# A change to a kernel

A Trainium2 kernel in raw Bass. Each change is traced through the code before it is run; then its result is given, and at the end why.

## The inputs

From the reference program:

~~~python
D_MODEL = 1024
BATCH = 1
SEQ = 1024
DEPTH = 1
DEC_BATCH = 1
DEC_SEQ = 32
PAST_LEN = 128
CHUNK = 64
Q_BLOCK = 128
T_BLOCK = 256
N_MEM = 256
EPS = 1e-6
NEG_INF = -1e30
MLA_HEADS = 8
MLA_Q_LORA = 384
MLA_KV_LORA = 256
MLA_NOPE = 64
MLA_ROPE = 32
MLA_V = 64
ROPE_THETA = 10000.0
MLA_SCALE = (MLA_NOPE + MLA_ROPE) ** -0.5
DIFF_HEADS = 8
DIFF_DH = 32
DIFF_V = 2 * DIFF_DH
DIFF_SCALE = DIFF_DH ** -0.5
MEM_HEADS = 4
MEM_DH = 128
MEM_SCALE = MEM_DH ** -0.5
PEER_HEADS = 8
PEER_NKEYS = 128
PEER_EXPERTS = PEER_NKEYS * PEER_NKEYS
PEER_DKEY = 256
PEER_HALF = PEER_DKEY // 2
PEER_TOPK = 16
BR_A = MLA_HEADS * MLA_V
BR_B = DIFF_HEADS * DIFF_V
BR_M = MEM_HEADS * MEM_DH
IN_SIZES = (MLA_Q_LORA, MLA_KV_LORA, MLA_ROPE, DIFF_HEADS * 2 * DIFF_DH, DIFF_HEADS * 2 * DIFF_DH, BR_B, BR_M)
IN_WIDTH = MLA_Q_LORA + MLA_KV_LORA + MLA_ROPE + 3 * DIFF_HEADS * 2 * DIFF_DH + BR_M
kernel_name = "streaming_hybrid_mla_diffattn_peer_step"
~~~

The reference program's inputs, by name, type and shape:

~~~text
x_prompt: float32 [1, 1024, 1024]
x_sample: float32 [1, 32, 1024]
cache_mla_ckv: float32 [1, 1, 128, 256]
cache_mla_krope: float32 [1, 1, 128, 32]
cache_diff_k: float32 [1, 1, 128, 8, 64]
cache_diff_v: float32 [1, 1, 128, 8, 64]
cache_mem_k: float32 [1, 1, 256, 4, 128]
cache_mem_v: float32 [1, 1, 256, 4, 128]
mem_prompt: float32 [1, 256, 1024]
norm_mix: float32 [1, 1024]
w_in: float32 [1, 1024, 2720]
mla_q_norm: float32 [1, 384]
w_uq: float32 [1, 384, 768]
mla_kv_norm: float32 [1, 256]
w_uk: float32 [1, 256, 512]
w_uv: float32 [1, 256, 512]
diff_lq1: float32 [1, 32]
diff_lk1: float32 [1, 32]
diff_lq2: float32 [1, 32]
diff_lk2: float32 [1, 32]
diff_subln: float32 [1, 64]
norm_mem: float32 [1, 1024]
w_mem_kv: float32 [1, 1024, 1024]
w_br_a: float32 [1, 512, 1024]
w_br_b: float32 [1, 512, 1024]
w_br_m: float32 [1, 512, 1024]
w_gate: float32 [1, 1024, 3072]
b_gate: float32 [1, 3072]
w_o: float32 [1, 1024, 1024]
norm_ffn: float32 [1, 1024]
peer_wq: float32 [1, 1024, 2048]
peer_subkeys: float32 [1, 8, 2, 128, 128]
peer_u: float32 [1, 16384, 1024]
peer_v: float32 [1, 16384, 1024]
norm_final: float32 [1024]
~~~

## The kernel

This version passes the check below. Parts that the changes do not touch are left out, as marked.

~~~python
import itertools
import math
from contextlib import ExitStack
import numpy as np
import concourse.bass as bass
from concourse import mybir
F32 = mybir.dt.float32
I32 = mybir.dt.int32
U32 = mybir.dt.uint32
ALU = mybir.AluOpType
ACT = mybir.ActivationFunctionType
AX = mybir.AxisListType.X
P = 128
D = 1024
DC = D // P
SEQ, DEC, PAST = 1024, 32, 128
TOK = SEQ + DEC
TILES = -(-TOK // P)
ROWS = TILES * P
PAD_ROWS = ROWS + 2 * P
CACHE = ROWS
KEYS = ROWS + PAST
MEM = 256
EPS = 1e-6
HEADS = 8
NOPE, ROPE, VD = 64, 32, 64
QK = NOPE + ROPE
MASKED = QK + SEQ // P
Q_LORA, KV_LORA = 384, 256
BR = 512
DDH = 32
MEM_HEADS, MDH = 4, 128
MLA_SCALE = QK ** -0.5
DIFF_SCALE = DDH ** -0.5
MEM_SCALE = MDH ** -0.5
CHUNK = 64
TOPK = 16
KEY_TILES = SEQ // P
SAMPLE = KEY_TILES
SAMPLE_KEYS = PAST + DEC
LAM_INIT = 0.8 - 0.6
PAIRS = HEADS // 2
BRANCHES = 3
QUERY = 2 * P
LOWEST = -3.0e38
HIGHEST = 3.0e38
Z_CQ, Z_KV = 0, Q_LORA
Z_DQ = Q_LORA + KV_LORA + ROPE
Z_DK, Z_DV, Z_MQ = Z_DQ + BR, Z_DQ + 2 * BR, Z_DQ + 3 * BR
HALF_BR = BR // 2
A_CHUNKS = [(Z_CQ, Q_LORA), (Z_KV, KV_LORA + ROPE)]
A_CHUNKS += [(lo + HALF_BR * i, HALF_BR) for lo in (Z_DQ, Z_MQ, Z_DK, Z_DV) for i in range(2)]
class Span:
    def __init__(self, i, tiles, place):
        self.i, self.tiles, self.nt, self.place = i, list(tiles), len(tiles), place
        self.sample = SAMPLE in tiles
        self.prompt = self.nt - self.sample
        self.rows = [min(P, TOK - t * P) for t in tiles]
        self.lo, self.n, self.width = place * P, sum(self.rows), self.nt * P
        self.keys = (max(t for t in tiles if t < SAMPLE) + 1) * P
# ... lines 61 to 67 stand in the diff
          if name != "memory" or sp.i == 0]
AT = {stage: i for i, stage in enumerate(STAGES)}
def sums(counts):
    return [sum(counts[:i]) for i in range(len(counts))]
def slope(h):
    return 2.0 ** (-8.0 * (h + 1) / HEADS)
def reach(eng, sem, value, base=0):
    if value > 0:
        eng.wait_ge(sem, base + value)
class InputsOrder:
    def __init__(self, sp):
        nt = sp.nt
        wide = [("dq", b) for b in range(4)] + [("mq", b) for b in range(4)]
        for name in ("dk", "dv"):
            for half in range(2):
                for i in range(nt):
                    wide.append((name, 2 * i + half))
        narrow = [(name, i) for i in range(nt) for name in ("lat", "ups", "heads")]
        self.units = []
        for k in range(max(len(wide), len(narrow))):
            self.units += wide[k:k + 1] + narrow[k:k + 1]
        for i in range(nt):
            self.units.insert(self.units.index(("dv", 2 * i)), ("dkturn", i))
        mm = [(name, i) for i in range(nt) for name in ("cq", "kv")]
        turn = [("h", 2 * i + j) for i in range(nt) for j in range(2)]
        for name, i in self.units:
            if name == "ups":
                mm += [(part, i) for part in ("q0", "q1", "k", "v")]
            elif name in ("dq", "mq", "dk", "dv"):
                mm.append((name, i))
            elif name == "lat":
                turn += [("cqT", i), ("kvT", i)]
            elif name == "heads":
                turn += [("kT", 2 * i), ("kT", 2 * i + 1), ("qT", 2 * i), ("qT", 2 * i + 1)]
            else:
                turn.append(("dkT", i))
        self.mm = {key: n for n, key in enumerate(mm)}
        self.turn = {key: n for n, key in enumerate(turn)}
        self.on_dve = [key[0] in ("cq", "kv") for key in mm]
        self.taken = [sum(d == self.on_dve[n] for d in self.on_dve[:n + 1]) for n in range(len(mm))]
        self.by_act = len(mm) - sum(self.on_dve)
        self.by_dve = sum(self.on_dve)
        self.turns, self.mms = len(turn), len(mm)
        self.chunk_end = []
        for c in range(len(A_CHUNKS)):
            if c < 2:
                key = (("cq", "kv")[c], nt - 1)
            else:
                name, half = ("dq", "mq", "dk", "dv")[(c - 2) // 2], (c - 2) % 2
                key = (name, 2 * half + 1) if name in ("dq", "mq") else (name, 2 * (nt - 1) + half)
            self.chunk_end.append(self.mm[key])
class AttendOrder:
    BLOCKS = 4
    def __init__(self, sp):
        self.nt, self.jobs, self.slots = sp.nt, [], []
        for g in range(PAIRS):
            for kind, heads in (("mla", 2), ("diff", 2), ("mem", 1)):
                for u in range(heads):
                    for t in sp.tiles:
                        keys = MEM if kind == "mem" else (t + 1) * P if t < KEY_TILES else SAMPLE_KEYS
                        self.jobs.append((g, kind, u, t, keys, len(self.slots)))
                        self.slots += [kind] * (2 if kind == "diff" else 1)
        self.n = len(self.jobs) // PAIRS
        self.last = {k: max(i for i, j in enumerate(self.jobs[:self.n]) if j[1] == k) for k in ("mla", "diff", "mem")}
        self.o_groups = 1
        assert sp.nt <= self.BLOCKS
        self.turn, self.o_turn, self.turns = {}, {}, 0
        for j in range(len(self.jobs) + 2):
            if j < len(self.jobs):
                self.turn[j] = self.turns
                self.turns += self.groups(j)
            if j % self.n == 1 and j > self.n:
                self.o_turn[j // self.n - 1] = self.turns
                self.turns += 3 * self.o_groups
        self.mixed = list(itertools.accumulate(int(j[1] == "diff") for j in self.jobs))
        self.shifted = list(itertools.accumulate(int(k == "diff") for k in self.slots))
        self.k_in = 48 if sp.sample else 16
        self.mems = 1 + sp.sample
    def groups(self, j):
        return -(-self.jobs[j][4] // (self.BLOCKS * P))
    def slots_of(self, j):
        return 2 if self.jobs[j][1] == "diff" else 1
# ... lines 150 to 152 left out
D_UNITS = (DC // 2) * UNITS
O_WIDTH = {"mla": VD, "diff": VD, "mem": MDH}
# ... lines 155 to 166 left out
GROUP = [(at, t, h) for at, t in enumerate(ORDER) for h in range(2 if t == SAMPLE else HEADS)]
FIRST = [next(n for n, g in enumerate(GROUP) if g[0] == at) for at in range(TILES)] + [GROUPS_ALL]
H2_LOADED = [sum(64 if t == SAMPLE else 16 for t in ORDER[at % 2:at + 1:2]) for at in range(TILES)]
PIECES = [sum(64 if t == SAMPLE else 256 for t in ORDER[:at]) for at in range(TILES + 1)]
def span_of(t):
    return next(sp for sp in SPANS if t in sp.tiles)
def tile_end(at):
    return FIRST[at + 1] * TOPK - 1 + V_LAG
class Kernel:
# ... lines 176 to 180 left out
    def memory(self):
        nc = self.nc
        self.top = 0
        def sb(ctx, name, shape, dt=F32):
            n = math.prod(shape[1:])
            self.top += n
# ... lines 187 to 194 left out
        self.q_scale = keep("q_scale", [P, PAIRS])
        self.cs = keep("cs", [P, TILES, ROPE])
        self.g_q, self.g_kv = keep("g_q", [P, Q_LORA]), keep("g_kv", [P, KV_LORA])
        self.b_gate = keep("b_gate", [P, BRANCHES, DC])
        self.g_o, self.neg_lam = keep("g_o", [P, VD]), keep("neg_lam", [P, 1])
        self.lam_sum, self.lam_exp, self.subln = keep("lam_sum", [P, 2]), keep("lam_exp", [P, 2]), keep("subln", [P, VD])
        self.A, self.C, self.D, self.E, self.F = [], [], [], [], []
        with ExitStack() as ctx:
            self.A.append(self.inputs_memory(ctx, SPANS[0], sb))
            self.lam_in, self.lam_junk = sb(ctx, "lam_in", [P, 4, DDH]), sb(ctx, "lam_junk", [P, 2, DDH])
            self.B = self.memory_memory(ctx, sb)
            self.k_mask = self.B["subT"][0:KEY_TILES, :, :].rearrange("p b n -> p (b n)")[:, 0:KEYS]
            self.q_mask = self.B["memT"][0:KEY_TILES, :, :, :].rearrange("p k c n -> p (k c n)")[:, 0:ROWS]
        self.experts_memory(keep)
        for sp in SPANS:
            above_hT = 0
            if sp.i:
                above_hT = self.top + DC * sp.width
                with ExitStack() as ctx:
                    self.A.append(self.inputs_memory(ctx, sp, sb))
            with ExitStack() as outer:
                first = sb(outer, f"DF_w{sp.i}", [P, DC, 2 * P]), sb(outer, f"DF_w_br{sp.i}", [P, 4, 2 * P])
                with ExitStack() as ctx:
                    self.pad(ctx, f"C_over_hT{sp.i}", above_hT, sb)
                    self.C.append(self.attend_memory(ctx, sp, sb))
                    above_attend = self.top
                with ExitStack() as ctx:
                    h2T = sb(ctx, f"h2T{sp.i}", [P, DC, sp.n])
                    self.F.append(self.score_memory(ctx, sp, sb, first))
                with ExitStack() as ctx:
                    fits = 2 if above_hT - self.top >= 2 * sp.n else 0
                    gate = [sb(ctx, f"D_gate{sp.i}_{k}", [P, sp.n]) for k in range(fits)]
                    self.pad(ctx, f"D_over_hT{sp.i}", above_hT, sb)
                    hT = sb(ctx, f"D_hT{sp.i}", [P, DC, sp.n]) if sp.i else None
                    mergedT = sb(ctx, f"mergedT{sp.i}", [P, DC, sp.n])
                    with ExitStack() as inner:
                        self.D.append(self.merge_memory(inner, sp, sb, first, above_attend, hT, gate))
                    with ExitStack() as inner:
                        self.E.append(self.out_memory(inner, sp, sb))
                self.D[-1]["mergedT"], self.C[-1]["oT"] = mergedT, self.D[-1]["oT"]
                self.E[-1]["h2T"] = self.F[-1]["h2T"] = h2T
        def psum(name, cols):
            return self.ctx.enter_context(nc.psum_tensor(name, [P, cols], F32))
        self.ps_s = [psum(f"scores{i}", D) for i in range(2)]
        self.ps_t, self.ps_o, self.ps_y = psum("turn", 512), psum("o", 512), psum("y_sum", D)
        self.ps_m = [self.ps_s[i // 2][:, 512 * (i % 2):512 * (i % 2 + 1)] for i in range(4)]
        self.ps_2 = [self.ps_t[:, :], self.ps_o[:, :]]
    def leave(self, n):
        self.top -= n
    def pad(self, ctx, name, top, sb):
        if top > self.top:
            sb(ctx, name, [P, top - self.top])
    def inputs_memory(self, ctx, sp, sb):
        m, i, nt = {}, sp.i, sp.nt
        m["hT"] = sb(ctx, f"A_hT{i}", [P, DC, sp.width])
        m["w_uq"] = sb(ctx, f"A_w_uq{i}", [P, Q_LORA // P, HEADS * QK])
        m["w_uk"], m["w_uv"] = (sb(ctx, f"A_w_{n}{i}", [P, KV_LORA // P, BR]) for n in ("uk", "uv"))
        m["cq"] = [sb(ctx, f"A_cq{i}_{t}", [P, Q_LORA]) for t in range(nt)]
        m["kv"] = [sb(ctx, f"A_kv{i}_{t}", [P, KV_LORA + ROPE]) for t in range(nt)]
        m["krr"] = sb(ctx, f"A_krr{i}", [P, nt, ROPE])
        m["cqT"], m["kvT"] = sb(ctx, f"A_cqT{i}", [P, Q_LORA]), sb(ctx, f"A_kvT{i}", [P, KV_LORA])
        m["v_sb"] = sb(ctx, f"A_v_sb{i}", [P, BR])
        m["row"] = [sb(ctx, f"A_row{i}_{t}", [P, BR]) for t in range(nt)]
        m["dkT"] = sb(ctx, f"A_dkT{i}", [P, 4, P])
        sb(ctx, f"A_above_scores{i}", [P, (896, 3200, 5376, 5376)[4 - nt] if i else 1])
        m["ms"], m["root"], m["rs"] = (sb(ctx, f"A_{n}{i}", [P, 3 * nt]) for n in ("ms", "root", "rs"))
        m["w_in"] = [sb(ctx, f"A_w_in{i}_{k}", [P, DC, Q_LORA if k == 0 else KV_LORA + ROPE]) for k in range(2)]
        with ExitStack() as inner:
            m["g_mix"] = sb(inner, f"A_g_mix{i}", [P, D])
            m["xt"] = [sb(inner, f"A_xt{i}_{k}", [P, D]) for k in range(2)]
            m["xn"] = [sb(inner, f"A_xn{i}_{k}", [P, D]) for k in range(2)]
        m["flat"] = [sb(ctx, f"A_flat{i}_{k}", [P, 512]) for k in range(2)]
        m["q_sb"], m["k_sb"] = sb(ctx, f"A_q_sb{i}", [P, HEADS, QK]), sb(ctx, f"A_k_sb{i}", [P, HEADS, QK])
        m["kT"], m["qT"] = sb(ctx, f"A_kT{i}", [P, HEADS, P]), sb(ctx, f"A_qT{i}", [P, HEADS, P])
        m["rot"] = sb(ctx, f"A_rot{i}", [P, 4, HEADS, ROPE // 2])
        return m
    def memory_memory(self, ctx, sb):
        m = {}
        m["w_uk"], m["w_uv"] = self.A[0]["w_uk"], self.A[0]["w_uv"]
        for name, shape in (("w_kv", [P, DC, 2 * BR]),
                            ("g_mem", [P, D]), ("cmk", [P, 2, BR]), ("cdk", [P, BR]), ("ckv", [P, KV_LORA]), ("ckr", [P, ROPE]),
# ... lines 276 to 291 stand in the diff
        m["k_mem"], m["v_mem"] = sb(ctx, f"C_k_mem{i}", [P, 2, MEM]), sb(ctx, f"C_v_mem{i}", [P, 2, 2, P])
        top = max(sp.keys, MEM)
        m["probs"] = [sb(ctx, f"C_probs{i}_{k}", [P, top]) for k in range(6)]
        m["pT"] = [sb(ctx, f"C_pT{i}_{k}", [P, max(top, 2 * P)]) for k in range(2)]
        m["o"] = {k: sb(ctx, f"C_o_{k}{i}", [P, nt, P]) for k in ("mla", "diff", "mem")}
        m["o_sq"] = sb(ctx, f"C_o_sq{i}", [P, nt * 2, VD])
        m["o_ms"], m["o_root"], m["o_rs"] = (sb(ctx, f"C_{n}{i}", [P, 2 * nt]) for n in ("o_ms", "o_root", "o_rs"))
        for n in ("ntop", "sums", "inv", "coef"):
            m[n] = sb(ctx, f"C_{n}{i}", [P, 8])
        return m
    def merge_memory(self, ctx, sp, sb, first, above_attend, hT, gate):
        m, i = {}, sp.i
        m["w_gate"] = [first[0]] + [sb(ctx, f"D_w_gate{i}_{b}", [P, DC, 2 * P]) for b in range(1, BRANCHES)]
        m["w_br"] = [first[1]] + [sb(ctx, f"D_w_br{i}_{b}", [P, 4, 2 * P]) for b in range(1, BRANCHES)]
        m["gate"] = gate or [sb(ctx, f"D_gate{i}_{k}", [P, sp.n]) for k in range(2)]
        m["part"], m["acc"] = sb(ctx, f"D_part{i}", [P, sp.n]), [sb(ctx, f"D_acc{i}_{k}", [P, sp.n]) for k in range(2)]
        m["w_o_at"] = self.top
        m["w_o"] = [sb(ctx, f"DE_w_o{i}_{c}", [P, D]) for c in range(W_O_HEAD if sp.n <= W_O_EARLY else 0)]
        self.pad(ctx, f"D_below_oT{i}", above_attend, sb)
        m["oT"] = sb(ctx, f"CD_oT{i}", [P, BRANCHES * 4, sp.n])
        m["hT"] = hT or sb(ctx, f"D_hT{i}", [P, DC, sp.n])
        return m
    def out_memory(self, ctx, sp, sb):
        m, i = {}, sp.i
        head, at = self.D[i]["w_o"], self.D[i]["w_o_at"]
        m["w_o"] = head + [sb(ctx, f"E_w_o{i}_{c}", [P, D]) for c in range(len(head), DC)]
        m["g_ffn"] = sb(ctx, f"E_g_ffn{i}", [P, D])
        m["ms"], m["root"], m["rs"] = (sb(ctx, f"E_{n}{i}", [P, 2]) for n in ("ms", "root", "rs"))
        if head:
            assert self.top <= at, (self.top, at)
            self.pad(ctx, f"E_over_w_o{i}", at + len(head) * D, sb)
        for n in ("x1", "h2"):
            m[n] = [sb(ctx, f"E_{n}{i}_{k}", [P, D]) for k in range(2)]
        return m
    def score_memory(self, ctx, sp, sb, first):
        m, i = {}, sp.i
        m["w_q"] = [first[0], sb(ctx, f"F_w_q{i}_1", [P, DC, QUERY])]
        m["skT"] = [first[1][:, 0:2, 0:P], sb(ctx, f"F_skT{i}_1", [P, 2, P])]
        m["qT"] = [sb(ctx, f"F_qT{i}_{k}", [P, 2, sp.n]) for k in range(2)]
        m["sc"] = [sb(ctx, f"F_sc{i}_{k}", [P, sp.nt, QUERY]) for k in range(2)]
        return m
    def experts_memory(self, keep):
        self.u_rows = [keep(f"G_u_rows{i}", [P, D]) for i in range(SLOTS_G)]
        self.v_rows = [keep(f"G_v_rows{i}", [P, D]) for i in range(SLOTS_G)]
        self.h2 = [keep(f"G_h2_{i}", [P, D]) for i in range(2)]
        self.x1, self.g_fin = keep("G_x1", [P, D]), keep("G_g_fin", [P, D])
        self.zw = [keep(f"G_zw{i}", [P, 4 * QUADS * 32]) for i in range(2)]
        self.sc = [keep(f"G_sc{i}", [P, 2, P]) for i in range(2)]
        self.best1, self.pos1 = keep("G_best1", [P, 2, TOPK]), keep("G_pos1", [P, 2, TOPK], U32)
        self.pos1f = keep("G_pos1f", [P, 2, TOPK])
        work = keep("G_work", [P, 2 * TOPK, TOPK])
        self.cand, self.cand_rest, self.hot = work[:, 0:TOPK, :], work[:, TOPK:2 * TOPK, :], work
        self.rest = self.cand_rest.rearrange("p a b -> p (a b)").rearrange("p (j n) -> p j n", n=P)
        self.best, self.sel = keep("G_best", [P, TOPK]), keep("G_sel", [P, TOPK], U32)
        self.part, self.partf = keep("G_part", [P, 2, TOPK], U32), keep("G_partf", [P, 2, TOPK])
        self.key = keep("G_key", [P, 2, TOPK])
        self.nbest, self.esum, self.einv = keep("G_nbest", [P, 1]), keep("G_esum", [P, 1]), keep("G_einv", [P, 1])
        self.egate = keep("G_egate", [P, TOPK])
        self.idx = [keep(f"G_idx{i}", [P, BLOCK], I32) for i in range(2)]
        self.idxT = [keep(f"G_idxT{i}", [P, BLOCK], I32) for i in range(3)]
        self.gates = [keep(f"G_gates{i}", [P, TOPK]) for i in range(4)]
        self.dots = [keep(f"G_dots{i}", [P, TOPK]) for i in range(2)]
        self.gelus = [keep(f"G_gelus{i}", [P, TOPK]) for i in range(2)]
        self.weights = [keep(f"G_weights{i}", [P, BLOCK]) for i in range(2)]
        self.wT = [keep(f"G_wT{i}", [P, BLOCK]) for i in range(2)]
        self.ms, self.root, self.rs = keep("G_ms", [P, 1]), keep("G_root", [P, 1]), keep("G_rs", [P, 1])
    def semaphores(self):
        nc = self.nc
        def sem(name):
            return nc.alloc_semaphore(name=name)
        def two(name):
            return [sem(f"{name}{i}") for i in range(2)]
        self.q_scaled, self.masks_zeroed, self.masks_cut, self.masks_out = (
            sem(n) for n in ("q_scaled", "masks_zeroed", "masks_cut", "masks_out"))
        self.made, self.consts_in, self.later_in, self.opened = sem("made"), sem("consts_in"), sem("later_in"), sem("opened")
        self.pe_left, self.act_left, self.dve_left = sem("pe_left"), sem("act_left"), sem("dve_left")
        self.iota_done, self.dist_done, self.dist_cut, self.lam_summed, self.lam_exped = (
            sem(n) for n in ("iota_done", "dist_done", "dist_cut", "lam_summed", "lam_exped"))
        self.a_x, self.a_w, self.a_up, self.a_g = two("a_x"), two("a_w"), sem("a_up"), sem("a_g")
        self.a_squares, self.a_roots, self.a_normed = sem("a_squares"), sem("a_roots"), sem("a_normed")
# ... lines 372 to 384 left out
        self.c_weighed, self.c_taken = sem("c_weighed"), sem("c_taken")
# ... lines 386 to 388 left out
        self.e_w, self.e_g, self.e_x, self.e_out = [sem(f"e_w{c}") for c in range(DC)], sem("e_g"), two("e_x"), two("e_out")
# ... lines 390 to 404 left out
    def counts(self):
# ... lines 406 to 411 left out
        self.c_job0 = sums([len(o.jobs) for o in C_OF])
        self.c_mix0 = sums([o.mixed[-1] for o in C_OF])
        self.c_turn0 = sums([o.turns for o in C_OF])
        self.c_mla0 = sums([PAIRS * (16 + o.k_in) for o in C_OF])
        self.c_vmla0 = sums([PAIRS * o.k_in for o in C_OF])
        self.c_diff0 = sums([PAIRS * (16 + 2 * o.k_in) for o in C_OF])
        self.c_mem0 = sums([PAIRS * (16 + 32 * o.mems) for o in C_OF])
# ... lines 419 to 422 left out
    def ticks(self):
        out = []
        for sp in SPANS:
# ... lines 426 to 431 left out
            for j in C_OF[sp.i].jobs:
                out += [(sp.i, "attend", (0.8 if j[1] == "mem" else 1.2 if j[1] == "mla" else 1.6) + 0.0035 * j[4])] * 2
# ... lines 434 to 440 left out
        for sp in SPANS:
# ... lines 442 to 473 left out
        for sp in SPANS:
# ... lines 475 to 490 left out
    def pool(self, pool):
# ... lines 492 to 508 left out
        for u, top in ((1, P), (0, P // 2)):
            for g in range(PAIRS):
                pool.memset(self.q_scale[0:top, g:g + 1], -DIFF_SCALE / slope(2 * g + u)).then_inc(self.q_scaled, 1)
            pool.wait_ge(self.q_scaled, PAIRS * (2 - u))
# ... lines 513 to 568 left out
    def inputs_sp(self, eng, sp):
# ... lines 570 to 573 left out
        if i == 0:
# ... lines 575 to 580 left out
            eng.dma_start(self.b_gate[:, :, :], a["b_gate"].rearrange("p (b e) -> p b e", e=DC)).then_inc(self.later_in, 16)
# ... lines 582 to 598 left out
        for name, u in o.units:
# ... lines 600 to 606 left out
            elif name == "ups":
                taken(("v", u))
                eng.dma_start(s["vm"][own, :], m["v_sb"][:, :]).then_inc(self.a_v_out, 16)
            elif name == "heads":
                turned(("kT", 2 * u + 1))
                eng.dma_start(s["kT"].rearrange("c p n -> p c n")[0:QK, :, own], m["kT"][0:QK, :, :]).then_inc(self.a_k_out, 16)
# ... lines 613 to 643 left out
    def masks_stored(self, eng):
        s = self.s
        eng.wait_ge(self.masks_cut, 2 + KEY_TILES)
        for h in range(HEADS):
            eng.dma_start(s["kT"][h, QK:MASKED, :], self.k_mask).then_inc(self.masks_out, 16)
# ... lines 649 to 658 left out
    def inputs_pe(self, pe, sp):
# ... lines 660 to 664 left out
        def turn(key, blocks, top):
# ... lines 666 to 668 left out
            for b, src in enumerate(blocks):
                last = pe.transpose(self.ps_2[n % 2][0:top, b * P:(b + 1) * P], src, ident[:, :])
# ... lines 671 to 686 left out
        def tokens(t):
            return [m["hT"][:, c, t * P:(t + 1) * P] for c in range(DC)]
        def columns(c, lo, n):
            return [m["w_in"][c % 2][:, k, lo:lo + n] for k in range(DC)]
# ... lines 691 to 707 left out
        for name, u in o.units:
# ... lines 709 to 719 left out
            elif name == "heads":
                pe.wait_ge(self.a_heads, self.nt0[i] + u + 1)
                for key, buf in (("kT", m["k_sb"]), ("qT", m["q_sb"])):
                    for j in range(2):
                        turn((key, 2 * u + j), [buf[:, 4 * j + b, :] for b in range(4)], QK)
            elif name in ("dq", "mq"):
# ... lines 726 to 729 left out
                product((name, u), columns(c, lo, P), [m["hT"][:, k, :] for k in range(DC)])
# ... lines 731 to 742 left out
    def inputs_act(self, act, sp):
# ... lines 744 to 749 left out
        def copy(key, dst, width, top):
            n = o.turn[key]
            act.wait_ge(self.a_turned, self.a_turn0[i] + n + 1)
            src = self.ps_2[n % 2][0:top, 0:width]
# ... lines 754 to 773 left out
        for name, u in o.units:
# ... lines 775 to 777 left out
            elif name == "ups":
# ... lines 779 to 781 left out
                take(("k", u), m["k_sb"][:, :, 0:NOPE], BR)
                if u:
                    act.wait_ge(self.a_v_out, 16 * (done0 + u))
                take(("v", u), m["v_sb"][:, :], BR)
            elif name == "heads":
                for key, out in (("kT", self.a_k_out), ("qT", self.a_q_out)):
# ... lines 788 to 791 left out
            elif name in ("dq", "mq"):
# ... lines 793 to 795 left out
                if name == "dq" and i == 0 and u == 0:
                    act.wait_ge(self.q_scaled, 2 * PAIRS)
# ... lines 798 to 905 left out
    def memory_loads(self, eng):
        m, a = self.B, self.a
        two = "(m p) n -> p m n"
        eng.dma_start(m["mem"][:, :, :], a["mem_prompt"].rearrange(two, p=P)).then_inc(self.b_mem, 16)
# ... lines 910 to 916 left out
    def memory_sp(self, eng, sp):
# ... lines 918 to 925 left out
        eng.dma_start(s["vm"][cache, :], m["v_sb"][:, :]).then_inc(self.b_stored, 16)
        eng.wait_ge(self.b_turn_out, 14)
        eng.dma_start(s["kT"].rearrange("c p n -> p c n")[0:QK, :, cache], m["kT"][0:QK, :, :]).then_inc(self.b_stored, 16)
        eng.wait_ge(self.b_mm_out, 6)
        eng.dma_start(s["mk"].rearrange(two, p=P), m["mk"][:, :, :]).then_inc(self.b_stored, 16)
        eng.dma_start(s["mv"].rearrange(two, p=P), m["mv"][:, :, :]).then_inc(self.b_stored, 16)
# ... lines 932 to 936 left out
    def memory_pe(self, pe, sp):
# ... lines 938 to 940 left out
        def turn(blocks, top=P):
# ... lines 942 to 944 left out
            for b, src in enumerate(blocks):
                last = pe.transpose(self.ps_2[n % 2][0:top, b * P:(b + 1) * P], src, ident[:, :])
            last.then_inc(self.b_turned, 1)
            count["turn"] += 1
        def product(lhs, w, lo):
# ... lines 950 to 952 left out
            for c in range(len(lhs)):
                last = pe.matmul(self.ps_m[n % 4], lhs[c], w[:, c, lo:lo + BR], start=(c == 0), stop=(c == len(lhs) - 1))
# ... lines 955 to 975 left out
        for k in range(2):
            pe.wait_ge(self.b_turn_out, 10 + 2 * k)
            for j in range(2):
                product([m["memT"][:, k, c, :] for c in range(DC)], m["w_kv"], j * BR)
        for k in range(2):
            pe.wait_ge(self.b_mm_out, 3 + 2 * k)
            turn([m["mk"][:, k, h * P:(h + 1) * P] for h in range(4)])
        pe.drain().then_inc(self.pe_left, 1)
        yield
    def memory_act(self, act, sp):
# ... lines 986 to 992 left out
        def copy(dst, width, top=P):
            n = count[0]
            act.wait_ge(self.b_turned, n + 1)
            src = self.ps_2[n % 2][0:top, 0:width]
# ... lines 997 to 1007 left out
            for j in range(2):
                copy(m["memT"][:, k, 4 * j:4 * j + 4, :], 512)
        for j in range(2):
            copy(m["kT"][0:QK, 4 * j:4 * j + 4, :], 512, QK)
        for k in range(2):
            copy(m["mkT"][:, :, k * P:(k + 1) * P], 512)
        act.drain().then_inc(self.act_left, 1)
        yield
    def memory_dve(self, dve, sp):
        m = self.B
        self.enter(dve, 0, "memory")
        dve.wait_ge(self.b_mem, 32)
        for k in range(2):
            dve.tensor_tensor_reduce(out=m["mn"][:, k, :], in0=m["mem"][:, k, :], in1=m["mem"][:, k, :], scale=1.0 / D, scalar=EPS,
                                     op0=ALU.mult, op1=ALU.add, accum_out=m["ms"][:, k:k + 1])
        dve.drain().then_inc(self.b_squares, 1)
        dve.wait_ge(self.lam_exped, 1)
        dve.tensor_scalar(self.neg_lam[:, :], self.lam_exp[:, 1:2], self.lam_exp[:, 0:1], -LAM_INIT, ALU.subtract, ALU.add)
        dve.wait_ge(self.b_roots, 1)
        dve.reciprocal(m["rs"][:, :], m["root"][:, :])
        dve.drain()
        for k in range(2):
            dve.scalar_tensor_tensor(out=m["mn"][:, k, :], in0=m["mem"][:, k, :], scalar=m["rs"][:, k:k + 1], in1=m["g_mem"][:, :],
                                     op0=ALU.mult, op1=ALU.mult).then_inc(self.b_normed, 1)
        dve.wait_ge(self.b_mm, 1)
        dve.tensor_copy(m["k_sb"][:, :, 0:NOPE], self.ps_m[0].rearrange("p (h d) -> p h d", d=NOPE)).then_inc(self.b_mm_out, 1)
        dve.wait_ge(self.b_small, 64)
        dve.tensor_copy(m["k_sb"][:, :, NOPE:], m["ckr"][:, :].unsqueeze(1).to_broadcast([P, HEADS, ROPE]))
        dve.drain().then_inc(self.b_keys, 1)
        for n, dst in enumerate((m["v_sb"][:, :], m["mk"][:, 0, :], m["mv"][:, 0, :], m["mk"][:, 1, :], m["mv"][:, 1, :])):
            dve.wait_ge(self.b_mm, n + 2)
            dve.tensor_copy(dst, self.ps_m[(n + 1) % 4]).then_inc(self.b_mm_out, 1)
        dve.drain().then_inc(self.dve_left, 1)
        yield
    def banks(self, sp):
        if sp.i:
            return [self.ps_t[:, :]], [self.ps_o[:, :]]
        return [self.ps_t[:, :], self.ps_y[:, 0:512]], [self.ps_o[:, :], self.ps_y[:, 512:D]]
    def load_keys(self, eng, sp, buf, top, src, c, signal):
        parts = [(0, 0, sp.keys)] + [(sp.keys, CACHE, PAST), (sp.keys + PAST, SEQ, DEC)] * sp.sample
        for lo, src_lo, n in parts:
            eng.dma_start(buf[0:top, lo:lo + n], src[c, :, src_lo:src_lo + n]).then_inc(signal, 16)
    def load_values(self, eng, sp, buf, rows, cache, g, signal):
        cols = slice(g * P, (g + 1) * P)
        eng.dma_start(buf[:, 0:sp.keys // P, :], rows[0:sp.keys, :].rearrange("(t p) n -> p t n", p=P)[:, :, cols]).then_inc(signal, 16)
        if sp.sample:
            eng.dma_start(buf[:, sp.keys // P, :], cache[:, cols]).then_inc(signal, 16)
            eng.dma_start(buf[0:DEC, sp.keys // P + 1, :], rows[SEQ:TOK, cols]).then_inc(signal, 16)
    def load_mla(self, eng, sp, g, u):
        m, s = self.C[sp.i], self.s
        eng.dma_start(m["q_mla"][u][0:MASKED, :], s["qT"][2 * g + u, :, sp.cols]).then_inc(self.c_mla[u], 16)
        self.load_keys(eng, sp, m["k_mla"][u], MASKED, s["kT"], 2 * g + u, self.c_mla[u])
    def attend_sp(self, eng, sp):
        m, o, a, s, i = self.C[sp.i], C_OF[sp.i], self.a, self.s, sp.i
        self.open_stage(eng, i, "attend")
        def scored(g, u):
            j = g * o.n + u * o.nt + o.nt - 1
            eng.wait_ge(self.c_scored, self.c_slot0[i] + o.jobs[j][5] + 1)
        for g in range(PAIRS):
            done = self.c_job0[i] + (g - 1) * o.n
            for u in range(2):
                if g:
                    scored(g - 1, u)
                if g or i == 0:
                    self.load_mla(eng, sp, g, u)
            if g:
                eng.wait_ge(self.c_weighed, done + o.last["mla"] + 1)
            if g or i == 0:
                self.load_values(eng, sp, m["v_mla"], s["vm"], s["vm"][CACHE:CACHE + PAST, :], g, self.c_vmla)
            if g:
                eng.wait_ge(self.c_weighed, done + o.last["diff"] + 1)
            eng.dma_start(m["q_diff"][:, :], s["dqT"][g, :, sp.cols]).then_inc(self.c_diff, 16)
            self.load_keys(eng, sp, m["k_diff"], P, s["dkT"], g, self.c_diff)
            self.load_values(eng, sp, m["v_diff"], s["dv"], a["cache_diff_v"], g, self.c_diff)
            if g:
                eng.wait_ge(self.c_weighed, done + o.last["mem"] + 1)
            eng.dma_start(m["q_mem"][:, :], s["mqT"][g, :, sp.cols]).then_inc(self.c_mem, 16)
            for k, v in enumerate((s["mv"], a["cache_mem_v"])[0:o.mems]):
                eng.dma_start(m["k_mem"][:, k, :], s["mkT"][k, g, :, :]).then_inc(self.c_mem, 16)
                eng.dma_start(m["v_mem"][:, k, :, :], v.rearrange("(t p) n -> p t n", p=P)[:, :, g * P:(g + 1) * P]).then_inc(self.c_mem, 16)
# ... lines 1088 to 1094 stand in the diff
    def attend_pe(self, pe, sp):
        m, o, i, nt = self.C[sp.i], C_OF[sp.i], sp.i, sp.nt
        ident, jobs = self.ident, o.jobs
        ps_t, ps_o = self.banks(sp)
        banks, outs = len(ps_t), len(ps_o)
        self.enter(pe, i, "attend")
        def free_slot(at):
            at -= 2
            if at < 0:
                return
            if o.slots[at] == "diff":
                pe.wait_ge(self.c_shifted, 2 * self.c_mix0[i] + o.shifted[at])
            else:
                pe.wait_ge(self.c_exped, self.c_slot0[i] + at + 1)
        def scores(j):
            g, kind, u, t, keys, slot = jobs[j]
            if t == sp.tiles[0]:
                if kind == "mla":
                    pe.wait_ge(self.c_mla[u], self.c_mla0[i] + (g + 1) * (16 + o.k_in))
                elif kind == "diff":
                    pe.wait_ge(self.c_diff, self.c_diff0[i] + (g + 1) * (16 + 2 * o.k_in))
                else:
                    pe.wait_ge(self.c_mem, self.c_mem0[i] + (g + 1) * (16 + 32 * o.mems))
            q = slice(sp.tiles.index(t) * P, (sp.tiles.index(t) + 1) * P)
            lo = 0 if t < SAMPLE else sp.keys
            for k in range(o.slots_of(j)):
                free_slot(slot + k)
            for c in range(0, keys, 512):
                n = min(512, keys - c)
                for k in range(o.slots_of(j)):
                    if kind == "mla":
                        lhs, rhs = m["q_mla"][u][0:MASKED, q], m["k_mla"][u][0:MASKED, lo + c:lo + c + n]
                    elif kind == "diff":
                        part = slice(DDH * (2 * u + k), DDH * (2 * u + k + 1))
                        lhs, rhs = m["q_diff"][part, q], m["k_diff"][part, lo + c:lo + c + n]
                    else:
                        lhs, rhs = m["q_mem"][:, q], m["k_mem"][:, int(t == SAMPLE), :]
                    last = pe.matmul(self.ps_s[(slot + k) % 2][:, c:c + n], lhs, rhs, start=True, stop=True)
                    if c + n == keys:
                        last.then_inc(self.c_scored, 1)
        def bank_free(n):
            reach(pe, self.c_turn_out, n - banks + 1, self.c_turn0[i])
        def turn(j, n):
            _, kind, _, _, keys, slot = jobs[j]
            if n == 0:
                if kind == "diff":
                    pe.wait_ge(self.c_mixed, self.c_mix0[i] + o.mixed[j])
                else:
                    pe.wait_ge(self.c_exped, self.c_slot0[i] + slot + 1)
            probs, at, c = m["probs"][slot % 6], o.turn[j] + n, o.BLOCKS * P * n
            bank_free(at)
            for b in range(c, min(keys, c + o.BLOCKS * P), P):
                w = min(P, keys - b)
                last = pe.transpose(ps_t[at % banks][0:w, b - c:b - c + P], probs[:, b:b + w], ident[:, :])
            last.then_inc(self.c_turned, 1)
        def weigh(j):
            g, kind, u, t, keys, _ = jobs[j]
            if j % o.n == 0:
                pe.wait_ge(self.c_vmla, self.c_vmla0[i] + (g + 1) * o.k_in)
            pe.wait_ge(self.c_turn_out, self.c_turn0[i] + o.turn[j] + o.groups(j))
            reach(pe, self.c_taken, j - outs + 1, self.c_job0[i])
            blocks = -(-keys // P)
            for b in range(blocks):
                w = min(P, keys - b * P)
                if kind == "mem":
                    v = m["v_mem"][:, int(t == SAMPLE), b, :]
                else:
                    tile = b if t < SAMPLE else sp.keys // P + b
                    v = m["v_" + kind][0:w, tile, VD * u:VD * (u + 1)]
                last = pe.matmul(ps_o[j % outs][:, 0:O_WIDTH[kind]], m["pT"][j % 2][0:w, b * P:(b + 1) * P], v,
                                 start=(b == 0), stop=(b == blocks - 1))
            last.then_inc(self.c_weighed, 1)
        def turn_o(g):
            at = o.o_turn[g]
            for kind in ("mla", "diff", "mem"):
                if kind == "diff":
                    pe.wait_ge(self.c_normed, PAIRS * i + g + 1)
                else:
                    pe.wait_ge(self.c_taken, self.c_job0[i] + g * o.n + o.last[kind] + 1)
                for c in range(o.o_groups):
# ... lines 1175 to 1195 left out
        turn_o(PAIRS - 1)
        pe.drain().then_inc(self.pe_left, 1)
    def attend_act(self, act, sp):
# ... lines 1199 to 1203 left out
        def exp(j):
            _, kind, _, _, keys, slot = jobs[j]
            act.wait_ge(self.c_maxed, self.c_job0[i] + j + 1)
            for k in range(o.slots_of(j)):
                col, at = 2 * (j % 4) + k, slot + k
                probs = m["probs"][at % 6]
                src = probs if kind == "diff" else self.ps_s[at % 2]
                act.activation(probs[:, 0:keys], src[:, 0:keys], ACT.Exp, bias=m["ntop"][:, col:col + 1],
                               scale=-1.0 if kind == "diff" else 1.0,
                               accum_out=m["sums"][:, col:col + 1]).then_inc(self.c_exped, 1)
        def copy(j):
            keys = jobs[j][4]
            if j >= 2:
                act.wait_ge(self.c_weighed, self.c_job0[i] + j - 1)
# ... lines 1218 to 1227 left out
        def take_o(j):
# ... lines 1229 to 1231 left out
            act.wait_ge(self.c_weighed, self.c_job0[i] + j + 1)
            act.wait_ge(self.c_inverse, self.c_job0[i] + j + 1)
            col, lo, w = 2 * (j % 4), 0 if kind == "mem" else VD * u, O_WIDTH[kind]
            act.activation(m["o"][kind][:, sp.tiles.index(t), lo:lo + w], ps_o[j % outs][:, 0:w], ACT.Copy,
                           scale=m["inv"][:, col:col + 1]).then_inc(self.c_taken, 1)
        def copy_o(g):
            at = o.o_turn[g]
            for n, kind in enumerate(("mla", "diff", "mem")):
                act.wait_ge(self.c_turned, self.c_turn0[i] + at + n + 1)
                act.activation(m["oT"][:, g + PAIRS * n, :], ps_t[(at + n) % banks][:, 0:sp.n], ACT.Copy).then_inc(self.c_turn_out, 1)
        exp(0)
        exp(1)
        for j in range(len(jobs) + 1):
# ... lines 1245 to 1251 left out
            k = j - o.last["diff"] - 2
            if k >= 0 and k % o.n == 0:
                act.wait_ge(self.c_squares, PAIRS * i + k // o.n + 1)
# ... lines 1255 to 1259 left out
        copy_o(PAIRS - 1)
        act.drain().then_inc(self.act_left, 1)
    def attend_dve(self, dve, sp):
# ... lines 1263 to 1265 left out
        def maximum(j):
# ... lines 1267 to 1269 left out
            if kind == "diff":
# ... lines 1271 to 1280 left out
        def mix(j):
# ... lines 1282 to 1285 left out
            if kind != "diff":
# ... lines 1287 to 1294 left out
        heads_view = m["o"]["diff"][:, :, :].rearrange("p t (u v) -> p (t u) v", v=VD)
        o_sq, o_rs = m["o_sq"], m["o_rs"]
        def square_o(g):
            dve.wait_ge(self.c_taken, self.c_job0[i] + g * o.n + o.last["diff"] + 1)
# ... lines 1299 to 1303 left out
        def norm_o(g):
            dve.wait_ge(self.c_roots, PAIRS * i + g + 1)
# ... lines 1306 to 1314 left out
        for j in range(len(jobs) + 1):
            if j + 1 < len(jobs):
                mix(j + 1)
            k = j - o.last["diff"] - 2
# ... lines 1319 to 1326 left out
        if o.last["diff"] + 2 == o.n:
            norm_o(PAIRS - 1)
        dve.drain().then_inc(self.dve_left, 1)
    def merge_sp(self, eng, sp):
        m, i = self.D[sp.i], sp.i
        self.open_stage(eng, i, "merge")
        for g in range(DC // 2):
# ... lines 1334 to 1348 left out
    def merge_pe(self, pe, sp):
        m, i, n = self.D[sp.i], sp.i, sp.n
        pe.wait_ge(self.d_h, 16 * (i + 1))
        for unit in range(D_UNITS):
# ... lines 1353 to 1356 left out
            if par == 0:
                pe.wait_ge(self.d_w[b], 32 * (DC // 2 * i + g + 1))
# ... lines 1359 to 1361 left out
            for c in range(DC):
                pe.matmul(gates[:, 0:n], m["w_gate"][b][:, c, block], m["hT"][:, c, :], start=(c == 0), stop=(c == DC - 1))
# ... lines 1364 to 1403 left out
    def out_sp(self, eng, sp):
        m, a, s, i, nt = self.E[sp.i], self.a, self.s, sp.i, sp.nt
        self.open_stage(eng, i, "out")
        self.load_w_o(eng, m, range(len(self.D[i]["w_o"]), DC))
# ... lines 1408 to 1426 left out
    def out_pe(self, pe, sp):
# ... lines 1428 to 1430 left out
        def project(t):
# ... lines 1432 to 1434 left out
            for c in range(DC):
                if t == 0:
                    pe.wait_ge(self.e_w[c], 16 * (i + 1))
                for half in range(2):
                    last = pe.matmul(self.ps_s[t % 2][0:r, 512 * half:512 * half + 512], mergedT[:, c, t * P:t * P + r],
                                     m["w_o"][c][:, 512 * half:512 * half + 512], start=(c == 0), stop=(c == DC - 1))
# ... lines 1441 to 1522 left out
    def score_pe(self, pe, sp):
        m, i, nt, n = self.F[sp.i], sp.i, sp.nt, sp.n
        pe.wait_ge(self.e_turn_out, 2 * (self.nt0[i] + nt))
        for h in range(HEADS):
            w, skT, qT = m["w_q"][h % 2], m["skT"][h % 2], m["qT"][h % 2]
            pe.wait_ge(self.f_w[h % 2], 32 * (HEADS // 2 * i + h // 2 + 1))
            for j in range(2):
# ... lines 1530 to 1532 left out
                for c in range(DC):
                    last = pe.matmul(self.ps_m[k % 2][:, 0:n], w[:, c, j * P:(j + 1) * P], m["h2T"][:, c, :],
                                     start=(c == 0), stop=(c == DC - 1))
# ... lines 1536 to 1704 left out
    def rows_of(self, t):
        if t == SAMPLE:
            return [(32 * c, 8 * c) for c in range(4)]
        return [(32 * c + 8 * q, 32 * q + 8 * c) for c in range(4) for q in range(4)]
    def load_scores(self, act, m):
        _, t, h = GROUP[m]
        sp = span_of(t)
        per = 16 * (1 + sp.sample)
        last = 4 * h + 3 if t == SAMPLE else h
        act.wait_ge(self.f_out[last % 2], self.f_out0[sp.i] + per * (last // 2 + 1))
        if t == SAMPLE:
# ... lines 1716 to 1720 left out
        sp = span_of(t)
        k = sp.tiles.index(t)
        act.wait_ge(self.e_out[k % 2], self.e_out0[k % 2][sp.i] + 32 * (k // 2 + 1))
    def load_h2(self, act, at):
# ... lines 1725 to 1729 left out
        if t == SAMPLE:
# ... lines 1731 to 1749 left out
    def spread(self, act, b):
        z, first = self.zw[b % 2], 4 if GROUP[2 * b][1] == SAMPLE else 0
# ... lines 1752 to 1826 left out
def build(nc, a, outs):
    s = dict(outs)
    for name, shape in (("hT", (DC, P, ROWS)), ("vm", (KEYS, BR)), ("kT", (HEADS, MASKED, KEYS)), ("qT", (HEADS, MASKED, ROWS)),
# ... lines 1830 to 1862 left out
def kernel(**inputs):
# ... lines 1864 to 1888 left out
    outs = {name: nc.dram_tensor(f"out_{name}", shape, F32, kind="ExternalOutput").ap() for name, shape in
            (("y", (P + TOK, D)), ("ckv", (ROWS, KV_LORA)), ("krope", (ROWS, ROPE)), ("dk", (ROWS, BR)), ("dv", (ROWS, BR)),
             ("mk", (MEM, BR)), ("mv", (MEM, BR)))}
# ... lines 1892 to 1896 left out
    return (rows("y", P, P + SEQ, 1, SEQ, D), rows("y", P + SEQ, P + TOK, 1, DEC, D),
            rows("ckv", 0, SEQ, *prompt, KV_LORA), rows("krope", 0, SEQ, *prompt, ROPE),
            rows("dk", 0, SEQ, *prompt, HEADS, VD), rows("dv", 0, SEQ, *prompt, HEADS, VD),
            rows("mk", 0, MEM, 1, 1, MEM, MEM_HEADS, MDH), rows("mv", 0, MEM, 1, 1, MEM, MEM_HEADS, MDH),
            rows("ckv", SEQ, TOK, *sample, KV_LORA), rows("krope", SEQ, TOK, *sample, ROPE),
            rows("dk", SEQ, TOK, *sample, HEADS, VD), rows("dv", SEQ, TOK, *sample, HEADS, VD))
~~~

## The check

Each version is built for the chip and then run in the instruction-level simulator with its race detector on. The run must end, and the outputs must be finite and agree with the reference within bounds. A version can fail by a data race, a semaphore race, a deadlock, NaN or inf, wrong values, a read of memory that it has not written, or a refusal by the build. The simulator fills memory that was never written with NaN and refuses most reads of bytes that still belong to an earlier tile. The race detector takes semaphore waits and drains, with what follows from them, as order. Queue order serves between TensorE's matmuls and transposes, except in the row-tile case below; on another engine it does not order a compute instruction's write after an earlier compute instruction's read, whatever the distance. It also counts as data races, when nothing orders them, two engines on one PSUM bank and 32-partition quadrant, reads included; two matmuls from different row tiles of one tiling mode into one bank and quadrant; and two Pool instructions in which different Q7 cores both read or both write the same 16 partitions, the cores being counted from each operand's start partition. A wait on an engine's compute instruction covers its earlier compute instructions. Most reads of SBUF or PSUM bytes last written under another tensor's name are refused, padding included.

## Change 1, to the kernel above

~~~diff
--- before.py
+++ after.py
@@ -61,7 +61,7 @@
         self.cols = slice(self.lo, self.lo + self.width)
     def own(self, k):
         return slice(self.tiles[k] * P, (self.tiles[k] + 1) * P)
-RUNS = ((0, 1), (2, 3, 4, SAMPLE), (5, 6, 7))
+RUNS = ((0, 1, SAMPLE), (2, 3, 4), (5, 6, 7))
 SPANS = [Span(i, run, sum(len(r) for r in RUNS[:i])) for i, run in enumerate(RUNS)]
 ORDER = [t for run in RUNS for t in run]
 STAGES = [(sp.i, name) for sp in SPANS for name in ("inputs", "memory", "attend", "merge", "out", "score")
@@ -276,16 +276,19 @@
                             ("sub", [P, 2 * HEADS, P]), ("mem", [P, 2, D]), ("mn", [P, 2, D]), ("ms", [P, 2]), ("root", [P, 2]),
                             ("rs", [P, 2]), ("memT", [P, 2, DC, P]), ("ckvT", [P, KV_LORA]), ("cmkT", [P, MEM_HEADS, MEM]),
                             ("mkT", [P, MEM_HEADS, MEM]), ("cdkT", [P, 4, P]), ("subT", [P, 2 * HEADS, P]), ("k_sb", [P, HEADS, QK]),
-                            ("v_sb", [P, BR]), ("kT", [P, HEADS, P]), ("mk", [P, 2, BR]), ("mv", [P, 2, BR])):
+                            ("v_sb", [P, BR]), ("kT", [P, HEADS, P])):
             m[name] = sb(ctx, f"B_{name}", shape)
+        m["mk"], m["mv"] = m["mem"][:, :, 0:BR], m["mem"][:, :, BR:D]
         return m
     def attend_memory(self, ctx, sp, sb):
         m, i, nt = {}, sp.i, sp.nt
         kw = sp.keys + (SAMPLE_KEYS if sp.sample else 0)
         vt = sp.keys // P + (2 if sp.sample else 0)
+        start = self.top
         m["q_mla"] = [sb(ctx, f"C_q_mla{i}_{u}", [P, sp.width]) for u in range(2)]
         m["k_mla"] = [sb(ctx, f"C_k_mla{i}_{u}", [P, kw]) for u in range(2)]
         m["v_mla"] = sb(ctx, f"C_v_mla{i}", [P, vt, P])
+        m["under_hT"] = "mla" if self.top - start >= DC * sp.n else "diff"
         m["q_diff"], m["k_diff"] = sb(ctx, f"C_q_diff{i}", [P, sp.width]), sb(ctx, f"C_k_diff{i}", [P, kw])
         m["v_diff"] = sb(ctx, f"C_v_diff{i}", [P, vt, P])
         m["q_mem"] = sb(ctx, f"C_q_mem{i}", [P, sp.width])
@@ -1088,7 +1091,7 @@
             for _ in range(2 * o.n):
                 yield
         self.load_merge(eng, sp, 0, 0)
-        eng.wait_ge(self.c_weighed, self.c_job0[i] + (PAIRS - 1) * o.n + o.last["mla"] + 1)
+        eng.wait_ge(self.c_weighed, self.c_job0[i] + (PAIRS - 1) * o.n + o.last[m["under_hT"]] + 1)
         eng.dma_start(self.D[i]["hT"][:, :, :], s["hT"].rearrange("c p n -> p c n")[:, :, sp.lo:sp.lo + sp.n]).then_inc(self.d_h, 16)
         yield
         yield
~~~

### Trace

1. Hunks, in order.
 - `RUNS` becomes `((0, 1, SAMPLE), (2, 3, 4), (5, 6, 7))`. This alters every `Span`, `ORDER`, and all A, C, D, E, F shapes and semaphore bases.
 - `B_mk` and `B_mv` go; `m["mk"]`, `m["mv"]` become the column halves of `B_mem`.
 - `attend_memory` records `under_hT`, "mla" or "diff".
 - `attend_sp` uses it in the `c_weighed` wait before the load of `D[i]["hT"]`.

2. Span values.
 - Span 0: place 0, rows 128, 128, 32, n 288, width 384, keys 256.
 - Span 1: place 3, n 384, keys 640, no sample.
 - Span 2: place 6, n 384, keys 1024, unchanged.
 SAMPLE is still last in its run, so `[0:sp.n]` slices still cut only its padding.

3. Do semaphore counts follow for span 0? `k_in` is 48 and `mems` is 2. `load_mla` adds 16 + 3·16 = 64, and PE waits `(g + 1) * (16 + o.k_in)` = 64. `c_diff` gets 16 + 48 + 48 = 112 against 16 + 2·48. `c_mem` gets 16 + 64 = 80 against 16 + 32·2. `c_vmla` gets 48 against `k_in`. The bases are sums over `C_OF`, so spans 1 and 2 follow with `k_in` 16 as appropriate.

4. Is the cache data there by attend 0? It reads `s["kT"]` and `s["vm"]` at CACHE, and `mkT[1]`, written by the memory stage with `b_stored`. Span 0 already read `mkT[0]` from that stage. The lines at the end of `memory_sp` and in `open_stage` are left out, so the final wait is not visible; nothing printed shows a partial one. SAMPLE's own rows come from span 0's inputs through `own`, columns 1024 on.

5. Attend sizes in span 0. `kw` = 256 + 160 = 416, `vt` = 4. The sample writes scores 0:160, transposes blocks of 128 and 32, and reads `v[0:32]` at tile 3, filled by `buf[0:DEC, ...]`. `probs` has 256 columns. `copy_o` reads 288 columns of one bank. Nothing exceeds a bank or a tile.

6. Alias of mk, mv on `mem`. Printed DVE reads of `mem` are in the two `tensor_tensor_reduce`, before `dve.drain().then_inc(self.b_squares, 1)`, and in the two `scalar_tensor_tensor` of the normalisation, after it. The normalisation writes `mn` and reads `mem`; that read precedes `dve.drain().then_inc(self.b_keys, 1)`. The first write into `mem` follows that drain, after `v_sb`. The drains do order them; DVE queue order alone would not order write after read. The DMA fill is covered by `wait_ge(self.b_mem, 32)`.

7. Readers of the aliases. Copies raise `b_mm_out`: k_sb 1, v_sb 2, mk0 3, mv0 4, mk1 5, mv1 6. PE waits 3 then 5; the stores wait 6. Halves 0:512 and 512:1024 are disjoint, and the name is still `B_mem`, so ownership holds. A `[P, 2, BR]` view with row step 1024 is legal as DVE, PE and DMA use it here, DVE and PE taking slices `[:, k, ...]` of it.

8. Space in stage A plus B. A0 grows by 1024 + 384 + 288 + 32 + 512 + 9 = 2249 columns; B shrinks by 2048. Net 201 columns, 804 bytes. The printed part of this peak is A0 23260, lambda 192, B 26406, constants 1089: 50947 of about 53248 columns. Lines 187 to 194 are left out, so the total cannot be formed. A1 now equals A2, pad 3200, which already fits.

9. D hT over C. For span 1, `first` takes 3072 columns and `above_hT` is 8·384 = 3072, so `fits` is 0 and D hT starts where C starts. The q_mla, k_mla and v_mla buffers hold 768 + 1280 + 640 = 2688, short of 3072. Would an mla wait leave a race on `q_diff`? Yes: the last 384 columns are exactly `q_diff`. The test selects "diff", whose last weigh follows all diff scores, and mla ones, on PE. Span 2 has 768 + 2048 + 1024 = 3840, hence "mla". Span 0 has 2112 < 2304, hence "diff", merely later, since its D hT lies above oT.

10. Can the later wait deadlock? All loads for the last pair are issued before it; the remaining mem jobs need none from SP. It closes there.

11. Other layout. F0 ends at 3072 + 2304 + 2048 + 256 + 1152 + 1536 = 10368, below A1's upper part at 15936. D0's `w_o_at` is 12960 against `above_attend` about 11.5K, so oT stays clear of C0.

12. Expert order. SAMPLE moves from groups 40, 41 to 16, 17. The block goes from 20 to 8, equal modulo 2 and 3; `FIRST`, `PIECES` and `H2_LOADED` are derived from `ORDER`. The mask code is left out; SAMPLE was already out of numeric place there.

13. Forecast: a pass. The riskiest new access is D hT of span 1 over `q_diff`, closed by `o.last[m["under_hT"]]`. The residual doubts are the unseen constants in the A0 plus B peak and hidden span-0 special cases.

Verdict before the run: it passes the check (chance of passing: 77 in 100).

### Result

The version passed the check. It also gave the right result on a Trainium2 chip.

## Why change 1 passed

A near version read memory that it had not written, or went out of bounds:

~~~text
RuntimeError: Attempt to read data for sbuf tensor C_q_diff1 (id: 247) accessed memory that's potentially conflicting with
  - D_hT1 (line 188, 
~~~

From that version to this one:

~~~diff
--- before.py
+++ after.py
@@ -285,7 +285,9 @@
         kw = sp.keys + (SAMPLE_KEYS if sp.sample else 0)
         vt = sp.keys // P + (2 if sp.sample else 0)
+        start = self.top
         m["q_mla"] = [sb(ctx, f"C_q_mla{i}_{u}", [P, sp.width]) for u in range(2)]
         m["k_mla"] = [sb(ctx, f"C_k_mla{i}_{u}", [P, kw]) for u in range(2)]
         m["v_mla"] = sb(ctx, f"C_v_mla{i}", [P, vt, P])
+        m["under_hT"] = "mla" if self.top - start >= DC * sp.n else "diff"
         m["q_diff"], m["k_diff"] = sb(ctx, f"C_q_diff{i}", [P, sp.width]), sb(ctx, f"C_k_diff{i}", [P, kw])
         m["v_diff"] = sb(ctx, f"C_v_diff{i}", [P, vt, P])
@@ -1090,5 +1092,5 @@
                 yield
         self.load_merge(eng, sp, 0, 0)
-        eng.wait_ge(self.c_weighed, self.c_job0[i] + (PAIRS - 1) * o.n + o.last["mla"] + 1)
+        eng.wait_ge(self.c_weighed, self.c_job0[i] + (PAIRS - 1) * o.n + o.last[m["under_hT"]] + 1)
         eng.dma_start(self.D[i]["hT"][:, :, :], s["hT"].rearrange("c p n -> p c n")[:, :, sp.lo:sp.lo + sp.n]).then_inc(self.d_h, 16)
         yield
~~~

The place most easily broken is span 1, now tiles 2, 3, 4 with n = 384. Its `D_hT1` holds DC·n = 8·384 = 3072 columns and starts where the attend buffers start. The mla buffers there hold q 2·384 = 768, k 2·640 = 1280 and v 5·128 = 640, together 2688. The remaining 384 columns are exactly `C_q_diff1`.

The near version waited only for `o.last["mla"]` of the last pair before the `hT` load. Diff score matmuls could still read `q_diff` after that, and the message names this pair: a read of `C_q_diff1` conflicting with `D_hT1`.

Here `m["under_hT"] = "mla" if self.top - start >= DC * sp.n else "diff"` finds 2688 < 3072 and picks "diff". The last diff weigh stands on PE after the scores of all that pair's mla and diff jobs. A wait on an engine's compute instruction covers its earlier compute instructions, so every read of `q_diff` is over before the DMA writes. The check's text supplies that rule; the arithmetic is the code's.

Span 2 has 768 + 2048 + 1024 = 3840 ≥ 3072 and keeps the mla wait.

The trace in hindsight. Step 9 decided it: 2688 against 3072, with the gap equal to `q_diff`. Step 1 overstates in saying that every `Span` and all shapes alter: span 2 and its shapes do not change, as step 2 says. Nothing later rests on it. Step 8 left the A-plus-B space total open because allocation lines are left out; the build and the pass settle that it fits. Steps 4 and 12 rested partly on left-out lines (the end of the memory stage, the expert masks); the pass settles that they hold in the simulator, and the chip run gave the right result. Step 11's "about 11.5K" is a rough figure; summed from where `first` starts, `above_attend` is 11538, below 12960, so its conclusion stands.

To carry over. When a change of tile grouping alters buffer sizes, recompute which old buffers a reused region covers, and check that the wait before the overwriting DMA covers the last reader of each one covered.
